# A change to a kernel

A Trainium2 kernel in raw Bass. Each change is traced through the code before it is run; then its result is given, and at the end why.

## The inputs

From the reference program:

~~~python
D_MODEL = 1024
BATCH = 1
SEQ = 1024
DEPTH = 1
DEC_BATCH = 8
DEC_SEQ = 1
PAST_LEN = 8192
PAGE_SIZE = 128
D_MIX = D_MODEL
D_HGRN = D_MIX // 2
D_S5 = D_MIX - D_HGRN
HGRN_HEAD_DIM = 128
HGRN_HEADS = D_HGRN // HGRN_HEAD_DIM
HGRN_CHUNK = 64
S5_GROUP_CH = 16
S5_GROUPS = D_S5 // S5_GROUP_CH
S5_STATE = 64
D_FF = ((8 * D_MODEL // 3 + 127) // 128) * 128
CONV_W = 3
D_IN_PROJ = 4 * D_HGRN + D_S5
ALPHA = (2 * DEPTH) ** 0.25
BETA = (8 * DEPTH) ** -0.25
LN_EPS = 1e-5
RMS_EPS = 1e-6
F_FLOOR = 1e-20
kernel_name = "hymba_hgrn2_s5_convffn_deepnorm_step"
~~~

The reference program's inputs, by name, type and shape:

~~~text
x_prompt: float32 [1, 1024, 1024]
x_sample: float32 [8, 1, 1024]
state_hgrn: float32 [1, 8, 4, 128, 128]
state_s5_re: float32 [1, 8, 32, 64]
state_s5_im: float32 [1, 8, 32, 64]
cache_ffn_conv: float32 [1, 8, 2, 5632]
w_in: float32 [1, 1024, 2560]
hgrn_lb_logits: float32 [1, 512]
hgrn_norm_g: float32 [1, 128]
s5_lambda_re: float32 [1, 32, 64]
s5_lambda_im: float32 [1, 32, 64]
s5_log_dt: float32 [1, 32]
s5_b_re: float32 [1, 32, 64, 16]
s5_b_im: float32 [1, 32, 64, 16]
s5_c_re: float32 [1, 32, 16, 64]
s5_c_im: float32 [1, 32, 16, 64]
s5_d: float32 [1, 512]
w_glu: float32 [1, 512, 512]
w_out: float32 [1, 1024, 1024]
ln1_g: float32 [1, 1024]
ln1_b: float32 [1, 1024]
w_ffn_up: float32 [1, 1024, 5632]
ffn_conv_w: float32 [1, 3, 5632]
ffn_conv_b: float32 [1, 5632]
w_ffn_down: float32 [1, 2816, 1024]
ln2_g: float32 [1, 1024]
ln2_b: float32 [1, 1024]
~~~

## The kernel

This version passes the check below. Parts that the changes do not touch are left out, as marked.

~~~python
import concourse.bass as bass
from concourse import mybir
from contextlib import ExitStack
F32 = mybir.dt.float32
F32R = mybir.dt.float32r
ALU = mybir.AluOpType
ACT = mybir.ActivationFunctionType
P = 128
D = 1024
KD = D // P
TP = 1024
NS = 8
T = TP + NS
NB = 3
CW = T // NB
# ... lines 16 to 43 left out
LEVELS = [1, 2, 4, 8, 16, 32, 64]
LAST = [(m, b) for m in range(2) for b in range(NB)] + [(m, b) for b in range(NB) for m in range(2, KD)]
HELD = 2 * NB
ACT_LEVEL = 6
HB = CH // 2
SB = CH // 4
LAST_BANKS = [3 * m + b for m, b in LAST[:HELD]]
# ... lines 51 to 61 stand in the diff
def unit_of(kind, h):
    return F_N + 3 * h + kind
DIRECT = (14, 15)
def rows_of(n):
    if n < GLU_N:
        return list(range(KD))
    if n < OUT_N:
# ... lines 69 to 91 left out
def order():
# ... lines 93 to 109 left out
    def run(step, h):
# ... lines 111 to 119 left out
        elif step in ("a+", "b+"):
            o.append(("hp_a", h + 1, "ab".index(step[0])))
# ... lines 122 to 231 left out
def bank_uses():
# ... lines 233 to 248 left out
    return {name: (i % 2, i // 2) for i, name in enumerate(names)}
# ... lines 250 to 266 left out
def stages():
    out = [("up", j) for j in range(PARTS[0][1])]
    for q, (j0, nk) in enumerate(PARTS[1:]):
# ... lines 270 to 272 left out
def slot(j, x):
    return 7 if x == "S4" and j % 2 else COMBOS.index(x)
# ... lines 275 to 280 left out
HI_COUNT = {w: i + 1 for i, w in enumerate(JOBS)}
LO_COUNT = {w: i + 1 for kinds in (("combo",), ("tile", "down", "last")) for i, w in enumerate(w for w in JOBS if w[0] in kinds)}
SUM_COUNT = {("combo", j, x): len(SUMS) * (j - PLAIN) + i + 1 for j in range(PLAIN, JT) for i, x in enumerate(SUMS)}
def group_count(j, name):
    return len(GROUPS) * (j - PLAIN) + [g for g, _ in GROUPS].index(name) + 1
def piece_count(j, name):
    return len(PIECES) * (j - PLAIN) + PIECES.index(name) + 1
def mix_count(j, name):
    return len(MIXES) * (j - PLAIN) + MIXES.index(name) + 1
def part_of(j):
    return max(q for q, (j0, _) in enumerate(PARTS) if j0 <= j)
# ... lines 292 to 310 left out
    before, user = {}, {}
# ... lines 312 to 334 left out
    def sync(self, token=None):
        token = token or self.last
        if token:
            self.eng.wait_ge(*token)
def layer(nc, xT, w_units, w_v, w_glu, w_out, w_up, w_dn, s5q, s5p, dskip, lbl, normg, lnp, convp, s0, cache_old,
          yT, hp, s5st, cache_new, hs, cache_row0):
    ctx = ExitStack()
    with ctx:
# ... lines 343 to 355 left out
        ones_ln = sb("ones_ln", [P, P])
# ... lines 357 to 359 left out
        psum = ctx.enter_context(nc.psum_tensor("psum", [P, 8, 512], F32))
# ... lines 361 to 418 left out
        R = sb("R", [P, KD, T])
# ... lines 420 to 428 left out
        RS = sb("RS", [P, T])
        sqacc = RS[:, 0:2 * CW].rearrange("p (i n) -> p i n", i=2)
# ... lines 431 to 436 left out
        hb = [sb(f"hb{i}", [P, T]) for i in range(2)]
# ... lines 438 to 445 left out
        def sems(names):
            return (sem(x) for x in names.split())
# ... lines 448 to 450 left out
        hi_done, lo_done = sems("hi_done lo_done")
# ... lines 452 to 454 left out
        act_own, dve_own, pool_own = sems("act_own dve_own pool_own")
        small_in, consts, dconsts = sems("small_in consts dconsts")
        xs_in, ks_out = sem("xs_in"), sem("ks_out")
        row_in = [sem(f"row_in{i}") for i in range(KD)]
        w0_in, w0_hi, w0_lo = sems("w0_in w0_hi w0_lo")
        x_hi, x_lo = sems("x_hi x_lo")
        wv_hi, wv_lo, x_used = sems("wv_hi wv_lo x_used")
        st_out = [sem(f"st_out{i}") for i in range(3)]
        prm_in, (lam_in, u_in, t_in) = two("prm_in"), sems("lam_in u_in t_in")
        param_asked, param_done = sems("param_asked param_done")
        wb_ready, ca_ready, k_ready = sems("wb_ready ca_ready k_ready")
        h5_ready, ys_out, s5_full, s5_out = sems("h5_ready ys_out s5_full s5_out")
        fq_in, (sg_in, s0_in, hp_saved, hs_saved) = two("fq_in"), sems("sg_in s0_in hp_saved hs_saved")
        sig_done, sg_done, kf_ready, qp_ready, lv_ready = sems("sig_done sg_done kf_ready qp_ready lv_ready")
        sf_ready, sq_ready, rms_e, o_full, o_out = sems("sf_ready sq_ready rms_e o_full o_out")
        vs_out, vb_in, sn_ready = sems("vs_out vb_in sn_ready")
        dg_used = sem("dg_used")
        ab_rows_in = [sem(f"ab_rows_in{i}") for i in range(HEADS)]
        g_hi, g_lo = sems("g_hi g_lo")
        z_ready, z_hi, z_lo, m_hi, m_lo = sems("z_ready z_hi z_lo m_hi m_lo")
        stage_in = [sem(f"stage_in{m}") for m in range(KD - 2)]
        wo_hi, wo_lo, out_done, out_evac = sems("wo_hi wo_lo out_done out_evac")
        acc1, mean1, xc1, sq1, sq1_low, sq_high = sems("acc1 mean1 xc1 sq1 sq1_low sq_high")
        sq1_all, sq2_all = sems("sq1_all sq2_all")
        var1, rstd1, t1, x1_hi, x1_lo, y_out = sems("var1 rstd1 t1 x1_hi x1_lo y_out")
        last_done, last_evac = sems("last_done last_evac")
# ... lines 481 to 487 stand in the diff
        w_hi, c_lo, w_lo, w_sum = sems("w_hi c_lo w_lo w_sum")
        tile_done, group_done, down_done, piece, mix = sems("tile_done group_done down_done piece mix")
        h_full = two("h_full")
        rs_out = [sem(f"rs_out{i}") for i in range(4)]
        down_evac = sem("down_evac")
        r_saved = two("r_saved")
        t_sum, t_hi, t_lo = sems("t_sum t_hi t_lo")
        block = ctx.enter_context(nc.Block())
        def banks(slot):
            return psum[:, 3 * slot:3 * slot + 3, 0:CW]
# ... lines 498 to 520 left out
        def blk(b):
            return slice(CW * b, CW * b + CW)
        def evacuated_last(m, b):
            return last_evac, LAST.index((m, b)) + 1
        def square(n):
            if n >= KD * (NB - 1) + SQ_SLOTS:
                return hb[1][:, blk(n % KD - SQ_SLOTS)]
# ... lines 528 to 533 stand in the diff
            i = int(x[2]) - 1
            return raw[int(x[1]) - 1][:, HW * i:HW * i + HW]
        def in_raw(n):
            return loaded[n % 2], 16 * (n // 2 + 1)
        def used(w):
            kind, j, x = w
            if kind == "combo":
# ... lines 541 to 544 left out
        def staged(m):
            return (RS[:, :], ub[0][:, 2:2 + T], ub[1][:, 2:2 + T], hb[1][:, :])[STAGE[m]]
# ... lines 547 to 565 left out
        def t_sums(x):
            return rows(R, *t_place(x))
        def t_low(x):
            return rows(TR, *t_place(x))
        def t_high(x):
            p = int(x[2])
            if x[:2] in ("T3", "T2"):
                return TH[:, 2 * p + ("T3", "T2").index(x[:2]), :, :]
# ... lines 574 to 579 left out
        def a_row(j):
            return RS[:, :] if j == held_row else hb[0][:, :]
# ... lines 582 to 590 left out
        def _(sp):
# ... lines 592 to 640 left out
            for step in ORDER:
# ... lines 642 to 668 left out
                elif kind == "hp_load":
# ... lines 670 to 673 left out
                    for i, dst in enumerate((FZ, Q)):
# ... lines 675 to 724 left out
                elif kind == "res_load":
# ... lines 726 to 728 left out
                    for m in range(KD):
                        sp.dma_start(R[:, m, :], xT[m]).then_inc(row_in[m], 16)
# ... lines 731 to 783 left out
            for b0, b1 in ((0, 2), (2, NB)):
                sp.wait_ge(x1_hi, KD * b1)
                for m in range(KD):
                    sp.dma_start(rscr[m][:, CW * b0:CW * b1], R[:, m, CW * b0:CW * b1]).then_inc(r_saved[b0 // 2], 16)
            for (kind, j), before, nxt in zip(STAGES[1:], STAGES, STAGES[2:] + [None]):
# ... lines 789 to 821 left out
                else:
# ... lines 823 to 827 left out
                    for m in range(KD):
                        if m >= 4:
                            weights_in(("last", j, m))
                        sp.dma_start(R[:, m, :], rscr[m]).then_inc(row_in[m], 16)
                    store_cache(JT - 1)
            for b in range(NB):
                for n, m in enumerate(range(KD) if b < END else END_ACT + END_DVE):
                    if b == END and m in END_DVE:
                        sp.wait_ge(y_last, END_DVE.index(m) + 1)
                    else:
                        sp.wait_ge(y_ready, KD * b + n + 1)
                    sp.dma_start(yT[m][:, blk(b)], R[:, m, blk(b)]).then_inc(y_out, 16)
# ... lines 840 to 846 left out
        def _(act):
# ... lines 848 to 877 left out
            for step in ORDER:
# ... lines 879 to 1005 left out
                elif kind == "mix":
# ... lines 1007 to 1010 left out
                    else:
                        b = step[2]
                        act.wait_ge(o_full, NB * c + b + 1)
                        me(act.activation(XH[:, c, blk(b)], O[:, blk(b)], ACT.Copy), m_hi)
                elif kind == "wv":
                    for k in range(KD):
                        act.wait_ge(row_in[k], 32)
                        me(act.activation(WVH[:, k, :], V[:, k, :], ACT.Copy), wv_hi)
                elif kind == "s5_param":
                    act.wait_ge(lam_in, 16)
                    me(act.activation(sm[:, 0, :], lam[:, 2, :], ACT.Exp), param_done)
                    act.wait_ge(param_asked, 2)
                    me(act.activation(sm[:, 2, :], sm[:, 1, :], ACT.Exp))
                    me(act.activation(sm[:, 3, :], sm[:, 1, :], ACT.Exp, scale=float(L)))
                    act.wait_ge(param_asked, 3)
                    me(act.activation(sm[:, 6:8, :], sm[:, 4:6, :], ACT.Sin), param_done)
            def square_used(n):
                b, m = n // KD, n % KD
                return (sq1_low, 4 * b + max(m, 1)) if m < 5 else (sq_high, 2 * b + max(m - 5, 1))
            def hi(w):
# ... lines 1031 to 1050 left out
                act.activation(dst, src, ACT.Copy).then_inc(w_hi, 1)
            def layer_norm1():
# ... lines 1053 to 1055 left out
                for b in range(NB):
                    for m in range(KD):
# ... lines 1058 to 1061 left out
                        me(act.activation(square(KD * b + m), R[:, m, blk(b)], ACT.Square), sq1)
# ... lines 1063 to 1069 left out
                    me(act.activation(hb[0][:, blk(b)], psum[:, 7, 0:CW], ACT.Ln, bias=eps_ln[:, :]))
                    me.sync()
                    me(act.activation(hb[0][:, blk(b)], hb[0][:, blk(b)], ACT.Exp, scale=-0.5), rstd1)
                    for m in range(KD):
                        act.wait_ge(t1, KD * b + m + 1)
                        r = R[:, m, blk(b)]
                        me(act.activation(r, r, ACT.Identity, scale=ln_sb[:, 0, m:m + 1], bias=ln_sb[:, 1, m:m + 1]))
                        me.sync()
                        me(act.activation(XH[:, m, blk(b)], r, ACT.Copy), x1_hi)
            layer_norm1()
            def evacuate_tile(j, s):
# ... lines 1081 to 1090 left out
                act.activation(b3(ub[s][:, 2:2 + T]), banks(s), ACT.Copy).then_inc(u_full, 1)
                act.activation(b3(hb[s][:, :]), banks(s), ACT.Identity, scale=cp[s][:, 2:3], bias=cp[s][:, 3:4]).then_inc(h_full[s], 1)
            def take(j, name, group, s, b, bank):
                act.wait_ge(group_done, group_count(j, group))
                act.wait_ge(conv_done, 2 * (j - 1) + s + 1)
                act.activation(ubq(s, b), psum[:, bank, 0:QW], ACT.Copy).then_inc(piece, 1)
            def tap(j, s):
# ... lines 1098 to 1105 left out
                act.activation(hb[s][:, :], ub[s][:, 2:2 + T], ACT.Identity, scale=cp[s][:, 2:3], bias=cp[s][:, 3:4]).then_inc(h_full[s], 1)
            def silu(j):
                act.wait_ge(conv_done, 2 * j + 2)
                act.activation(hb[1][:, :], hb[1][:, :], ACT.Silu).then_inc(silu_done, 1)
            def gated_hi(j):
# ... lines 1111 to 1114 left out
                act.activation(gated("H", j - PARTS[q][0]), a_row(j), ACT.Copy).then_inc(a_hi, 1)
            def high(x):
                act.wait_ge(t_sum, T_SUMS.index(x) + 1)
                if x[:2] in ("T1", "T4"):
                    act.wait_ge(tile_done, 2 * (PLAIN - 1))
                act.activation(t_high(x), t_sums(x), ACT.Copy).then_inc(t_hi, 1)
            for s in range(2):
                evacuate_tile(0, s)
            for (kind, j), before, nxt in zip(STAGES[1:], STAGES, STAGES[2:] + [None]):
# ... lines 1124 to 1206 left out
                else:
                    act.wait_ge(group_done, group_count(JT - 1, GROUPS[-1][0]))
                    gated_hi(held_row)
                    for m in range(2, KD):
# ... lines 1211 to 1215 left out
                        act.activation(XH[:, m, 0:n], raw[m % 2][:, 0:n], ACT.Copy).then_inc(w_hi, 1)
# ... lines 1217 to 1220 left out
            def squares(b):
                for i, m in enumerate(range(KD) if b < END else END_SQUARES):
                    if b == END and m >= SHIFT_OF:
                        act.wait_ge(*evacuated_last(m, b))
                    else:
                        act.wait_ge(xc2, KD * b + m + 1)
                    n = KD * b + i - SQ_SLOTS
                    if 0 <= n < KD * (NB - 1) and n % KD < 5:
                        act.wait_ge(sq_used, 4 * (n // KD) + max(n % KD, 1))
                    elif 0 <= n < KD * (NB - 1):
                        act.wait_ge(sq_high, 2 * (NB + n // KD) + max(n % KD - 5, 1))
                    me(act.activation(square(KD * b + i), R[:, m, blk(b)], ACT.Square), sq2)
            def inverse(b):
# ... lines 1234 to 1240 stand in the diff
            squares(0)
            inverse(0)
            for m in range(KD):
                act.wait_ge(t2, m + 1)
# ... lines 1245 to 1267 stand in the diff
            me = Lane(pool, pool_own)
            def split_lo(n, slot, width):
                pool.wait_ge(hi_done, n + 1)
                me(pool.tensor_tensor(wl[slot][:, 0:width], raw[slot][:, 0:width], wh[slot][:, 0:width].bitcast(F32), ALU.subtract), lo_done)
            me(pool.memset(ident[:, :], 0.0))
            me.sync()
            me(pool.affine_select(out=ident[:, :], in_=ident[:, :], compare_op=ALU.not_equal, fill=1.0, base=0,
# ... lines 1275 to 1281 left out
            me(pool.affine_select(out=wide_masks[:, 0, :], in_=wide_masks[:, 0, :], compare_op=ALU.not_equal, fill=1.0, base=0,
                                  pattern=[[-1, P]], channel_multiplier=1))
            for l, hh in enumerate(LEVELS[:ACT_LEVEL - 1]):
# ... lines 1285 to 1287 left out
                me(pool.affine_select(out=v, in_=v, compare_op=ALU.is_ge, fill=0.0, base=0,
                                      pattern=[[-2 * hh, P // (2 * hh)], [0, hh]], channel_multiplier=1))
                me.sync()
                me(pool.affine_select(out=v, in_=v, compare_op=ALU.is_ge, fill=0.0, base=hh - 1,
# ... lines 1292 to 1306 left out
            def add_squares_x1(b, m):
# ... lines 1308 to 1310 left out
                a = sqacc[:, 0, :]
                pool.tensor_tensor(a, square(KD * b) if m == 1 else a, square(KD * b + m), ALU.add).then_inc(sq1_low, 1)
            for b in range(NB):
                acc = hb[1][:, blk(b)]
                top = KD - 1 if b < NB - 1 else KD - 2
                for m in range(1, top + 1):
# ... lines 1317 to 1322 left out
                    summed = me(pool.tensor_tensor(acc, R[:, 0, blk(b)] if m == 1 else acc, R[:, m, blk(b)], ALU.add),
                                acc1 if m == top else None)
                    if b and m == 2:
# ... lines 1326 to 1328 left out
                        pool.wait_ge(sq_high, 2 * b)
                        pool.tensor_tensor(sqacc[:, 0, :], sqacc[:, 0, :], sqacc[:, 1, :], ALU.add).then_inc(sq1_all, 1)
            for k in range(1, 5):
                add_squares_x1(NB - 1, k)
            def lo(w):
# ... lines 1334 to 1341 left out
                pool.tensor_tensor(dst, src, high.bitcast(F32), ALU.subtract).then_inc(w_lo, 1)
# ... lines 1343 to 1349 left out
            def add_squares(b, m):
                pool.wait_ge(sq2, KD * b + m + 1)
                a = sqacc[:, 0, :]
                if m == 1 and b:
                    pool.wait_ge(var2, b)
                pool.tensor_tensor(a, square(KD * b) if m == 1 else a, square(KD * b + m), ALU.add).then_inc(sq_used, 1)
                pool.wait_ge(sq_used, 4 * b + m)
            for b in range(NB):
                acc = hb[1][:, blk(b)]
                top = (KD - 1, KD - 2, SHIFT_OF - 1)[b]
                for m in range(1, top + 1):
                    pool.wait_ge(*evacuated_last(m, b))
                    if m > 1:
                        me.sync(summed)
                    summed = me(pool.tensor_tensor(acc, R[:, 0, blk(b)] if m == 1 else acc, R[:, m, blk(b)], ALU.add),
                                racc2 if m == top else None)
                    if b and m == 3 - b:
                        for k in range(1, 5):
# ... lines 1368 to 1391 stand in the diff
        @block.tensor
        def _(pe):
            def product(slot, k, xh, xl, b, first, last):
                w_h, w_l = wh[slot][:, k * P:(k + 1) * P], wl[slot][:, k * P:(k + 1) * P]
                for p_, (w, x) in enumerate(((w_h, xh), (w_h, xl), (w_l, xh))):
                    ins = nc.tensor.matmul(psum[:, 3 * slot + b, 0:CW], w, x[:, k, blk(b)],
                                           start=(first and p_ == 0), stop=(last and p_ == 2))
                return ins
            def products(slot, k, xh, xl, first, last, needs=((), (), ())):
                w_h, w_l = wh[slot][:, k * P:(k + 1) * P], wl[slot][:, k * P:(k + 1) * P]
                for p_, (w, x) in enumerate(((w_h, xh), (w_h, xl), (w_l, xh))):
                    for event in needs[p_]:
                        pe.wait_ge(*event)
                    for b in range(NB):
                        ins = nc.tensor.matmul(psum[:, 3 * slot + b, 0:CW], w, x[:, k, CW * b:CW * b + CW],
# ... lines 1407 to 1416 left out
            def out_rows(i, rows):
                m, b = OUTS[i]
                for k in rows:
                    w_h, w_l = (w[m - 2][:, k * P:(k + 1) * P] for w in (WOH, WOL))
                    for p_, (w, x) in enumerate(((w_h, XH), (w_h, XL), (w_l, XH))):
                        last = nc.tensor.matmul(psum[:, out_bank(i), 0:CW], w, x[:, k, blk(b)],
# ... lines 1423 to 1428 left out
            for i in range(WARM):
                nc.tensor.matmul(psum[:, 5, 0:P], ones_rms[:, :], ones_ln[:, :], start=True, stop=True)
            for step in ORDER:
# ... lines 1432 to 1462 left out
                elif kind == "values":
# ... lines 1464 to 1467 left out
                    for k in range(KD):
# ... lines 1469 to 1475 left out
                        for p_, (x, w) in enumerate(((XH, WVH), (XH, WVL), (XL, WVH))):
# ... lines 1477 to 1498 left out
                elif kind == "s5_d":
# ... lines 1500 to 1502 left out
                    for q in (step[2],):
                        for i, x in enumerate(("re", "im")):
# ... lines 1505 to 1512 left out
                elif kind == "s5_y":
                    pe.wait_ge(h5_ready, c + 1)
                    pe.wait_ge(t_in, 16 * L * (c + 1))
                    for q in (step[2],):
# ... lines 1517 to 1519 left out
                        for n, pair in enumerate(pairs):
                            for e, g in enumerate(pair):
                                nc.tensor.matmul(o[n][e], TM[:, g, :], U[:, g, 0:NS + NL], start=(n == 0), stop=False, skip_group_check=True)
                        for n, pair in enumerate(pairs):
                            for i in range(2):
                                for e, g in enumerate(pair):
# ... lines 1526 to 1601 left out
                elif kind == "ms":
# ... lines 1603 to 1605 left out
                    u.done(nc.tensor.matmul(u.ps[:, 0:CW], ones_rms[:, :], KTQ[:, blk(b)], start=True, stop=True))
# ... lines 1607 to 1620 left out
            def mean_x1(b):
# ... lines 1622 to 1624 left out
                if b < NB - 1:
                    nc.tensor.matmul(psum[:, 6, 0:CW], ones_ln[:, :], hb[1][:, blk(b)], start=True, stop=True).then_inc(mean1, 1)
                    return
                nc.tensor.matmul(psum[:, 6, 0:CW], ones_ln[:, :], hb[1][:, blk(b)], start=True, stop=False)
                pe.wait_ge(out_evac, 6 * (b + 1))
                nc.tensor.matmul(psum[:, 6, 0:CW], ones_ln[:, :], R[:, KD - 1, blk(b)], start=False, stop=True).then_inc(mean1, 1)
            def variance_x1(b):
                if b < NB - 1:
# ... lines 1633 to 1635 left out
                    nc.tensor.matmul(psum[:, 7, 0:CW], ones_ln[:, :], sqacc[:, 0, :], start=True, stop=True).then_inc(var1, 1)
# ... lines 1637 to 1639 left out
                nc.tensor.matmul(psum[:, 7, 0:CW], ones_ln[:, :], sqacc[:, 0, :], start=True, stop=False)
                pe.wait_ge(sq_high, 2 * (b + 1))
                nc.tensor.matmul(psum[:, 7, 0:CW], ones_ln[:, :], sqacc[:, 1, :], start=False, stop=True).then_inc(var1, 1)
            for bank in range(2):
                pe.wait_ge(free[bank], sum(1 for b, k in USES.values() if b == bank))
            for i, (m, b) in enumerate(OUTS):
# ... lines 1646 to 1674 left out
            def three(bank, w, k, xh, xl, start, stop, go_on=False):
                w_h, w_l = w
                for p_, (a, x) in enumerate(((w_h, xh), (w_h, xl), (w_l, xh))):
                    ins = nc.tensor.matmul(psum[:, bank, 0:CW], a[:, k * P:(k + 1) * P], x, start=(start and p_ == 0), stop=(stop and p_ == 2),
# ... lines 1679 to 1696 left out
            def quarters(bank, w, k, xh, xl, start, stop, go_on):
                w_h, w_l = w
                for p_, (a, x) in enumerate(((w_h, xh), (w_h, xl), (w_l, xh))):
# ... lines 1700 to 1702 left out
            def up_pair(j, before):
                e = j - PLAIN
                for name, combo in GROUPS:
# ... lines 1706 to 1736 left out
                    if e == 0 and product_of in ("P4", "P5", "P6", "P7"):
                        x = {"P4": "T4", "P5": "T1", "P6": "T2", "P7": "T3"}[product_of] + name[2]
                        pe.wait_ge(t_lo, T_PARTS.index(x) + 1)
# ... lines 1740 to 1769 left out
            def group(i, ks):
                m, b = LAST[i]
                bank = LAST_BANKS[i % HELD]
                for k in ks:
                    r = slice(k * P, (k + 1) * P)
                    w_h, w_l = (wh[m][:, r], wl[m][:, r]) if m < 2 else (XH[:, m, r], XL[:, m, r])
                    for p_, (w, x) in enumerate(((w_h, "H"), (w_h, "L"), (w_l, "H"))):
                        last = nc.tensor.matmul(psum[:, bank, 0:CW], w, gated(x, k)[:, blk(b)],
# ... lines 1778 to 1780 left out
            def mean(b):
                pe.wait_ge(racc2, b + 1)
                if b:
                    pe.wait_ge(xc2, KD * b)
                if b == 0 or b == END:
                    nc.tensor.matmul(psum[:, 6, 0:CW], ones_ln[:, :], hb[1][:, blk(b)], start=True, stop=True).then_inc(mean2, 1)
                    return
                nc.tensor.matmul(psum[:, 6, 0:CW], ones_ln[:, :], hb[1][:, blk(b)], start=True, stop=False)
                pe.wait_ge(*evacuated_last(KD - 1, b))
                nc.tensor.matmul(psum[:, 6, 0:CW], ones_ln[:, :], R[:, KD - 1, blk(b)], start=False, stop=True).then_inc(mean2, 1)
# ... lines 1791 to 1797 stand in the diff
                if b == 0:
                    pe.wait_ge(*low_done(("last", q, m)))
                if i == 0:
                    pe.wait_ge(a_lo, held_row)
                    pe.wait_ge(mix, mix_count(JT - 1, "C111"))
                if i == NB:
# ... lines 1804 to 1809 left out
            for i in range(HELD, len(LAST)):
# ... lines 1811 to 1814 left out
                if (m, b) in ((2, 2), (5, 2), (6, 2)):
                    cut = 2 if m == 2 else NK
                    group(i, range(cut))
                    if m == 2:
                        mean(1)
                    elif m == 5:
                        variance(1)
                    else:
                        mean(END)
                    group(i, range(cut, nk))
                else:
                    group(i, range(nk))
                if (m, b) == (3, 1):
                    mean(0)
                elif (m, b) == (6, 1):
                    variance(0)
            for m in range(SHIFT_OF, KD):
# ... lines 1832 to 1842 stand in the diff
            TT, TS, STT = dve.tensor_tensor, dve.tensor_scalar, dve.scalar_tensor_tensor
            def use(name):
                b, k = USES[name]
                dve.wait_ge(fill[b], k + 1)
                return psum[:, 6 + b, :], (free[b], k + 1)
            me(dve.memset(ones_rms[:, :], 1.0 / P))
            me(dve.memset(ones_ln[:, :], 1.0 / D), dconsts)
# ... lines 1850 to 1858 left out
            def powers(A, top):
                m, n = 1, A.shape[2]
                while m < top:
# ... lines 1862 to 1867 left out
                    me(TT(A[:, 0, :, m + 1:m + 1 + w], u_[0][:, 0], u_[1][:, 1], ALU.subtract))
                    do(TT(A[:, 1, :, m + 1:m + 1 + w], u_[0][:, 1], u_[1][:, 0], ALU.add))
                    m *= 2
            def s5_angle():
# ... lines 1872 to 1877 left out
                do(TS(S(10), S(10), ROUND, None, ALU.subtract))
                do(STT(S(9), S(10), -TWO_PI_1, S(9), ALU.mult, ALU.add))
                do(STT(S(9), S(10), -TWO_PI_2, S(9), ALU.mult, ALU.add))
                do(STT(S(9), S(10), -TWO_PI_3, S(9), ALU.mult, ALU.add))
# ... lines 1882 to 1886 left out
            def s5_param():
# ... lines 1888 to 1906 left out
                do(TT(S(17), S(17), S(18), ALU.subtract))
# ... lines 1908 to 1910 left out
                for i in range(3):
# ... lines 1912 to 1915 left out
                    me(TT(ox, S(25), S(26), ALU.subtract))
# ... lines 1917 to 1919 left out
            def split(dst, src, hi):
                return TT(dst, src, hi.bitcast(F32), ALU.subtract)
# ... lines 1922 to 1932 left out
            me(TT(lbt[:, 1, :], lbt[:, 0, :], lbt[:, 0, :], ALU.subtract), param_asked)
# ... lines 1934 to 1938 left out
            me(TT(lb[:, :], lbt[:, 2, :], lbt[:, 2, :], ALU.subtract))
            me.sync()
            me(TS(oml[:, :], lb[:, :], -1.0, 1.0, ALU.mult, ALU.add))
            def s5_prep(c):
# ... lines 1943 to 1948 left out
                for i, (x, y) in enumerate(((bre, bim), (bim, bre))):
# ... lines 1950 to 1954 left out
                me(TT(bb[0][:, :, :], t0[0], t1[0], ALU.subtract))
# ... lines 1956 to 1961 left out
                do(TT(CA[0][:, :, :, :], u0, u1, ALU.subtract))
                me(TT(u0, bj(cre), bt(PWv[:, 1]), ALU.mult))
                do(TT(u1, bj(cim), bt(PWv[:, 0]), ALU.mult))
                do(STT(CA[1][:, :, :, :].rearrange("p r t j -> p (r t j)"), ta5[:, 0:PR * (L + 1) * 16], -1.0,
                       tb5[:, 0:PR * (L + 1) * 16], ALU.mult, ALU.subtract), ca_ready)
# ... lines 1967 to 1976 left out
                for i, op in ((0, ALU.subtract), (1, ALU.add)):
# ... lines 1978 to 1980 left out
            def s5_k(c):
                for q in range(2):
# ... lines 1983 to 1987 left out
                    do(STT(KS[:, q, 0:16], eye16[:, :], dk[:, c, q:q + 1], KS[:, q, 0:16], ALU.mult, ALU.add), k_ready)
# ... lines 1989 to 1992 left out
            def s5_d(c):
                r4 = slice(PR * c, PR * c + PR)
                for q in range(2):
# ... lines 1996 to 2010 left out
                    me(TT(G5[1][:, r2, :], x2, x3, ALU.subtract))
# ... lines 2012 to 2029 left out
                me(TT(H5[0][:, :, NS + 1:HC], G5[0][:, :, :], G5[1][:, :, :], ALU.subtract))
# ... lines 2031 to 2036 left out
                t4 = [x[:, 32 * i:32 * i + 32].rearrange("p (r b) -> p r b", b=NS) for i, x in enumerate((ta5, ta5, ta5, ta5))]
# ... lines 2038 to 2043 left out
                me(TT(t4[0], t4[0], t4[1], ALU.subtract))
# ... lines 2045 to 2206 left out
            def add_squares(b):
                a = sqacc[:, 1, :]
                for m in (6, 7):
                    dve.wait_ge(sq1, KD * b + m + 1)
                    if m > 6:
                        dve.wait_ge(sq_high, 2 * b + 1)
                    me(TT(a, square(KD * b + 5) if m == 6 else a, square(KD * b + m), ALU.add), sq_high)
            def scale_x1(b):
                def low(m):
                    dve.wait_ge(x1_hi, KD * b + m + 1)
                    me(TT(XL[:, m, blk(b)], R[:, m, blk(b)], XH[:, m, blk(b)].bitcast(F32), ALU.subtract), x1_lo)
                dve.wait_ge(rstd1, b + 1)
                for m in range(KD):
                    me(TT(R[:, m, blk(b)], R[:, m, blk(b)], hb[0][:, blk(b)], ALU.mult), t1)
                    if m >= LOW_AFTER:
                        low(m - LOW_AFTER)
                    if b < NB - 1 and m in (4, 7):
                        evacuate(OUTS.index((6 if m == 4 else 7, b + 1)))
# ... lines 2225 to 2229 left out
            for i, (m, b) in enumerate(OUTS):
# ... lines 2231 to 2249 left out
            def low(x):
                dve.wait_ge(t_hi, T_PARTS.index(x) + 1)
                dve.tensor_tensor(t_low(x), t_sums(x), t_high(x).bitcast(F32), ALU.subtract).then_inc(t_lo, 1)
            def combine_rows(p, part):
                b11, b12, b21, b22 = rows(R, 0, 2 * p), rows(R, 0, 2 * p + 1), rows(R, KH, 2 * p), rows(R, KH, 2 * p + 1)
                if part == 0:
                    dve.wait_ge(r_saved[p], 16 * KD)
                    combine(b11, b12, b11, ALU.subtract)
                    combine(b12, b22, b12, ALU.subtract)
                    return
                dve.wait_ge(t_sum, 4 * p + 1)
                combine(b22, b22, b11, ALU.subtract)
                dve.wait_ge(t_sum, 4 * p + 3)
                combine(b21, b21, b22, ALU.subtract)
            def add_up(j, x):
# ... lines 2265 to 2270 left out
                s2, s3 = half(WS, COMBOS.index("S2")), half(WS, COMBOS.index("S3"))
                if x == "S3":
                    for s in range(2):
                        dve.wait_ge(*in_raw(LOAD["up", j, s]))
                    a, b_, op = raw_half("A11"), raw_half("A21"), ALU.subtract
                elif x == "S2":
                    dve.wait_ge(w_sum, SUM_COUNT["combo", j, "S3"])
                    a, b_, op = raw_half("A22"), s3, ALU.subtract
                elif x == "S1":
                    a, b_, op = raw_half("A21"), raw_half("A22"), ALU.add
                else:
                    dve.wait_ge(w_sum, SUM_COUNT["combo", j, "S2"])
                    a, b_, op = raw_half("A12"), s2, ALU.subtract
                TT(dst, a, b_, op).then_inc(w_sum, 1)
            def low_up(j, x):
# ... lines 2286 to 2288 left out
                TT(half(wl, i), src, half(wh, i).bitcast(F32), ALU.subtract).then_inc(c_lo, 1)
            def gated_lo(j):
                dve.wait_ge(a_hi, j + 1)
                k = j - PARTS[part_of(j)][0]
                TT(gated("L", k), a_row(j), gated("H", k).bitcast(F32), ALU.subtract).then_inc(a_lo, 1)
            def conv(j, s):
# ... lines 2295 to 2297 left out
                h_, u_, w = hb[s], ub[s], cp[s]
                STT(h_[:, 0:TP], u_[:, 1:1 + TP], w[:, 1:2], h_[:, 0:TP], ALU.mult, ALU.add)
                STT(h_[:, TP:T], w[:, 12:20], w[:, 1:2], h_[:, TP:T], ALU.mult, ALU.add).then_inc(h0_ready, 1)
                dve.wait_ge(h0_ready, 2 * j + s + 1)
                STT(h_[:, 0:TP], u_[:, 0:TP], w[:, 0:1], h_[:, 0:TP], ALU.mult, ALU.add)
                STT(h_[:, TP:T], w[:, 4:12], w[:, 0:1], h_[:, TP:T], ALU.mult, ALU.add).then_inc(conv_done, 1)
            def gate(j):
# ... lines 2305 to 2307 left out
                TT(a_row(j), hb[0][:, :], hb[1][:, :], ALU.mult).then_inc(a_ready, 1)
# ... lines 2309 to 2322 left out
            for (kind, j), before, nxt in zip(STAGES[1:], STAGES, STAGES[2:] + [None]):
# ... lines 2324 to 2387 left out
                elif kind == "down":
                    conv(before[1], 1)
                    for m in range(KD):
# ... lines 2391 to 2393 left out
                        if j == 0:
                            STT(r, r, ALPHA, banks(m % 2), ALU.mult, ALU.add).then_inc(down_evac, 1)
# ... lines 2396 to 2415 left out
            def center(b):
                dve.wait_ge(mean2, b + 1)
                for m in range(KD):
                    dve.wait_ge(*evacuated_last(m, b))
                    me(TT(R[:, m, blk(b)], R[:, m, blk(b)], psum[:, 6, 0:CW], ALU.subtract), xc2)
            def add_last_squares(b):
                a = sqacc[:, 1, :]
                if b:
                    dve.wait_ge(var2, b)
                for m in (6, 7):
                    dve.wait_ge(sq2, KD * b + m + 1)
                    if m > 6:
                        dve.wait_ge(sq_high, 2 * (NB + b) + 1)
                    TT(a, square(KD * b + 5) if m == 6 else a, square(KD * b + m), ALU.add).then_inc(sq_high, 1)
            def scale(b, ms=range(KD)):
# ... lines 2431 to 2437 stand in the diff
            shifted = {}
            for i, (m, b) in enumerate(LAST):
                if (m, b) == (SHIFT_OF, END):
                    dve.wait_ge(mean2, NB)
                    for n in range(SHIFT_OF, KD):
# ... lines 2443 to 2449 stand in the diff
                    me.sync(shifted[m])
                dve.wait_ge(last_done, i + 1)
                dve.wait_ge(row_in[m], 64)
                me(TT(R[:, m, blk(b)], R[:, m, blk(b)], psum[:, LAST_BANKS[i % HELD], 0:CW], ALU.add), last_evac)
                if (m, b) == (3, 1):
                    center(0)
                elif (m, b) == (5, 1):
                    add_last_squares(0)
                elif (m, b) == (6, 1):
                    scale(0, range(3))
                elif (m, b) == (7, 1):
                    scale(0, range(3, KD))
                    center(1)
# ... lines 2463 to 2493 stand in the diff
         ((2 * JT, P, 2 + NS), "cache_new"), ((NS, HEADS, P, P), "hs"), ((NS, 2 * FF), "cache_row0")]
def _layout(x_prompt, x_sample, state_hgrn, state_s5_re, state_s5_im, cache_ffn_conv, w_in, hgrn_lb_logits, hgrn_norm_g,
            s5_lambda_re, s5_lambda_im, s5_log_dt, s5_b_re, s5_b_im, s5_c_re, s5_c_im, s5_d, w_glu, w_out, ln1_g, ln1_b,
            w_ffn_up, ffn_conv_w, ffn_conv_b, w_ffn_down, ln2_g, ln2_b):
    import numpy as np
    def tiles(w, kt, nt):
# ... lines 2500 to 2544 left out
~~~

## The check

Each version is built for the chip and then run in the instruction-level simulator with its race detector on. The run must end, and the outputs must be finite and agree with the reference within bounds. A version can fail by a data race, a semaphore race, a deadlock, NaN or inf, wrong values, a read of memory that it has not written, or a refusal by the build. The simulator fills memory that was never written with NaN and refuses most reads of bytes that still belong to an earlier tile.

## Change 1, to the kernel above

~~~diff
--- before.py
+++ after.py
@@ -51,11 +51,12 @@
 SQ_SLOTS = 6
 END = NB - 1
 SHIFT_OF = 6
-END_SQUARES = (6, 0, 1, 2, 3, 4, 5, 7)
+END_SQUARES = (6, 0, 1, 2, 3, 4, 7, 5)
+END_SUMMED = 5
 END_POOL = (0, 1)
 END_ACT = (2, 0, 3, 1, 4)
 END_DVE = (5, 6, 7)
-POOL_SCALED = (6, 7)
+LATE = (6, 7)
 LOW_AFTER = 2
 OUTS = [(m, b) for b in range(NB) for m in range(2, KD)]
 AHEAD = [*range(HEADS, KD), *range(HEADS - 1)]
@@ -481,7 +482,7 @@
         racc2, mean2, xc2, sq2, sq_used = sems("racc2 mean2 xc2 sq2 sq_used")
         var2, rstd2, t2, y_ready = sems("var2 rstd2 t2 y_ready")
         y_last = sem("y_last")
-        rest_act, t2_pool = sems("rest_act t2_pool")
+        rest_done, t2_pool = sems("rest_done t2_pool")
         cp_in, cache_out = two("cp_in"), two("cache_out")
         halo, u_full, h0_ready, conv_done, silu_done = sems("halo u_full h0_ready conv_done silu_done")
         a_ready, a_hi, a_lo = sems("a_ready a_hi a_lo")
@@ -528,6 +529,7 @@
             return ub[n % SQ_SLOTS // NB][:, blk(n % NB)]
         end_mean = hb[0][:, blk(0)]
         end_square = hb[1][:, blk(END)]
+        rstd = psum[:, 7, 0:CW]
         def half(buf, slot):
             return buf[slot // 2][:, HW * (slot % 2):HW * (slot % 2) + HW]
         def raw_half(x):
@@ -1234,7 +1236,9 @@
                 act.wait_ge(var2, b + 1)
                 me(act.activation(hb[0][:, blk(b)], psum[:, 7, 0:CW], ACT.Ln, bias=eps_ln[:, :]))
                 me.sync()
-                me(act.activation(hb[0][:, blk(b)], hb[0][:, blk(b)], ACT.Exp, scale=-0.5), rstd2)
+                me(act.activation(rstd, hb[0][:, blk(b)], ACT.Exp, scale=-0.5), rstd2)
+                if b == END:
+                    me(act.activation(hb[0][:, blk(b)], hb[0][:, blk(b)], ACT.Exp, scale=-0.5), rstd2)
             def affine(b, m):
                 me(act.activation(R[:, m, blk(b)], R[:, m, blk(b)], ACT.Identity,
                                   scale=ln_sb[:, 2, m:m + 1], bias=ln_sb[:, 3, m:m + 1]), y_ready)
@@ -1245,23 +1249,18 @@
                 affine(0, m)
             squares(1)
             inverse(1)
-            for m in range(KD - len(POOL_SCALED)):
+            for m in range(KD):
+                if m == LATE[0]:
+                    act.wait_ge(mean2, END)
+                    squares(END)
                 act.wait_ge(t2, KD + m + 1)
                 affine(1, m)
-            act.wait_ge(mean2, END)
-            squares(END)
-            act.wait_ge(mean2, NB + 1)
-            me(act.activation(end_square, psum[:, 0, 0:CW], ACT.Square), rest_act)
-            me(act.activation(end_mean, psum[:, 0, 0:CW], ACT.Copy), rest_act)
             inverse(END)
-            for i, m in enumerate(POOL_SCALED):
-                act.wait_ge(t2_pool, i + 1)
-                affine(1, m)
             for m in END_ACT:
                 if m in END_POOL:
-                    act.wait_ge(t2_pool, len(POOL_SCALED) + END_POOL.index(m) + 1)
+                    act.wait_ge(t2_pool, END_POOL.index(m) + 1)
                 else:
-                    act.wait_ge(t2, 2 * KD - len(POOL_SCALED) + m - len(END_POOL) + 1)
+                    act.wait_ge(t2, 2 * KD + m - len(END_POOL) + 1)
                 affine(END, m)
         @block.gpsimd
         def _(pool):
@@ -1368,24 +1367,20 @@
                             add_squares(b - 1, k)
                         pool.wait_ge(sq_high, 2 * (NB + b))
                         pool.tensor_tensor(sqacc[:, 0, :], sqacc[:, 0, :], sqacc[:, 1, :], ALU.add).then_inc(sq2_all, 1)
-            pool.wait_ge(rstd2, END)
-            for m in POOL_SCALED:
-                pool.wait_ge(xc2, KD + m + 1)
-                pool.tensor_tensor(R[:, m, blk(1)], R[:, m, blk(1)], hb[0][:, blk(1)], ALU.mult).then_inc(t2_pool, 1)
             pool.wait_ge(var2, END)
             a = sqacc[:, 0, :]
-            for i in range(1, 4):
+            for i in range(1, END_SUMMED):
                 pool.wait_ge(sq2, KD * END + i + 1)
                 if i > 1:
                     me.sync(summed)
                 summed = me(pool.tensor_tensor(a, square(KD * END) if i == 1 else a, square(KD * END + i), ALU.add),
-                            sq2_all if i == 3 else None)
-            pool.wait_ge(rest_act, 2)
+                            sq2_all if i == END_SUMMED - 1 else None)
+            pool.wait_ge(rest_done, 1)
             off = {}
             for m in END_POOL:
                 pool.wait_ge(xc2, KD * END + m + 1)
                 off[m] = me(pool.tensor_tensor(R[:, m, blk(END)], R[:, m, blk(END)], end_mean, ALU.subtract))
-            pool.wait_ge(rstd2, NB)
+            pool.wait_ge(rstd2, NB + 1)
             for m in END_POOL:
                 me.sync(off[m])
                 pool.tensor_tensor(R[:, m, blk(END)], R[:, m, blk(END)], hb[0][:, blk(END)], ALU.mult).then_inc(t2_pool, 1)
@@ -1791,7 +1786,7 @@
             def variance(b):
                 pe.wait_ge(sq2_all, b + 1)
                 if b:
-                    pe.wait_ge(rstd2, b)
+                    pe.wait_ge(t2, KD * b)
                 nc.tensor.matmul(psum[:, 7, 0:CW], ones_ln[:, :], sqacc[:, 0, :], start=True, stop=True).then_inc(var2, 1)
             for i in range(HELD):
                 m, b = LAST[i]
@@ -1832,11 +1827,14 @@
                 pe.wait_ge(*evacuated_last(m, END))
                 last = nc.tensor.matmul(psum[:, 0, 0:CW], ones_ln[:, :], R[:, m, blk(END)], start=(m == SHIFT_OF), stop=(m == KD - 1))
             last.then_inc(mean2, 1)
-            pe.wait_ge(rstd2, END)
-            pe.wait_ge(sq2_all, 3)
-            nc.tensor.matmul(psum[:, 7, 0:CW], ones_ln[:, :], sqacc[:, 0, :], start=True, stop=False)
-            pe.wait_ge(sq_high, 4 * NB + 2)
-            nc.tensor.matmul(psum[:, 7, 0:CW], ones_ln[:, :], sqacc[:, 1, :], start=False, stop=True).then_inc(var2, 1)
+            pe.wait_ge(t2, 2 * KD)
+            for n in range(END_SUMMED, KD):
+                pe.wait_ge(sq2, KD * END + n + 1)
+                nc.tensor.matmul(psum[:, 7, 0:CW], ones_ln[:, :], square(KD * END + n), start=(n == END_SUMMED), stop=False)
+            pe.wait_ge(rest_done, 2)
+            nc.tensor.matmul(psum[:, 7, 0:CW], ones_ln[:, :], end_square, start=False, stop=False)
+            pe.wait_ge(sq2_all, NB)
+            nc.tensor.matmul(psum[:, 7, 0:CW], ones_ln[:, :], sqacc[:, 0, :], start=False, stop=True).then_inc(var2, 1)
         @block.vector
         def _(dve):
             me = Lane(dve, dve_own)
@@ -2431,7 +2429,7 @@
                 dve.wait_ge(rstd2, b + 1)
                 for m in ms:
                     dve.wait_ge(xc2, KD * b + m + 1)
-                    me(TT(R[:, m, blk(b)], R[:, m, blk(b)], hb[0][:, blk(b)], ALU.mult), t2)
+                    me(TT(R[:, m, blk(b)], R[:, m, blk(b)], rstd, ALU.mult), t2)
             def shift(m, event=None):
                 r = R[:, m, blk(END)]
                 return me(STT(r, psum[:, 6, 0:CW], -KD / SHIFT_OF, r, ALU.mult, ALU.add), event)
@@ -2443,7 +2441,7 @@
                         dve.wait_ge(row_in[n], 64)
                         shifted[n] = shift(n)
                 if (m, b) == (KD - 1, END):
-                    for n in range(SHIFT_OF):
+                    for n in range(SHIFT_OF - 1):
                         dve.wait_ge(*evacuated_last(n, END))
                         shift(n, xc2)
                 if b == END and m >= SHIFT_OF:
@@ -2463,31 +2461,28 @@
                 elif (m, b) == (3, 2):
                     add_last_squares(1)
                 elif (m, b) == (5, 2):
-                    scale(1, range(KD - len(POOL_SCALED)))
-            a = sqacc[:, 1, :]
-            base = 2 * (NB + END)
-            dve.wait_ge(var2, END)
-            for n in range(3):
-                dve.wait_ge(sq2, KD * END + n + 6)
-                if n:
-                    dve.wait_ge(sq_high, base + n)
-                TT(a, a if n else square(KD * END + 4), square(KD * END + n + 5), ALU.add).then_inc(sq_high, 1)
-            dve.wait_ge(rest_act, 1)
-            dve.wait_ge(sq_high, base + 3)
-            STT(a, end_square, -float(KD), a, ALU.mult, ALU.add).then_inc(sq_high, 1)
+                    scale(1, range(LATE[0]))
+            dve.wait_ge(*evacuated_last(SHIFT_OF - 1, END))
+            shift(SHIFT_OF - 1, xc2)
+            scale(1, LATE)
+            dve.wait_ge(mean2, NB + 1)
+            mean = psum[:, 0, 0:CW]
+            me(dve.tensor_copy(end_mean, mean), rest_done)
+            me.sync()
+            me(STT(end_square, mean, -float(KD), end_mean, ALU.mult, ALU.mult), rest_done)
             later = [m for m in range(KD) if m not in END_POOL]
-            dve.wait_ge(rest_act, 2)
             off = {}
             for m in later:
+                dve.wait_ge(sq2, KD * END + END_SQUARES.index(m) + 1)
                 r = R[:, m, blk(END)]
-                off[m] = me(TT(r, r, end_mean, ALU.subtract))
+                off[m] = me(TT(r, r, mean, ALU.subtract))
             dve.wait_ge(rstd2, NB)
             for m in later:
                 me.sync(off[m])
                 r = R[:, m, blk(END)]
-                me(TT(r, r, hb[0][:, blk(END)], ALU.mult), t2)
+                me(TT(r, r, rstd, ALU.mult), t2)
             for m in END_DVE:
-                dve.wait_ge(t2, 2 * KD - len(POOL_SCALED) + later.index(m) + 1)
+                dve.wait_ge(t2, 2 * KD + later.index(m) + 1)
                 r = R[:, m, blk(END)]
                 me(TS(r, r, ln_sb[:, 2, m:m + 1], ln_sb[:, 3, m:m + 1], ALU.mult, ALU.add), y_last)
 _OUTS = [((KD, P, T), "yT"), ((HEADS, P, P), "hp"), ((HEADS, P, 2, PR, NS + 1), "s5st"),
~~~

### Trace

1. Hunks in order.
- Constants: END_SQUARES becomes (6,0,1,2,3,4,7,5), END_SUMMED=5, LATE=(6,7).
- Semaphore rest_act becomes rest_done.
- `rstd` names PSUM bank 7, columns 0:344.
- `inverse`: Exp now writes bank 7, and for END a second Exp writes hb[0] blk(2). Both increment rstd2.
- ACT tail: squares(END) sits inside the affine(1,m) loop, the copies of bank 0 are gone, and the t2 and t2_pool counts change.
- Pool: no scaling of rows 6 and 7 of block 1, and four adds instead of three. It waits on rest_done 1 and rstd2 4.
- PE: variance(1) waits on t2. The final variance reads three squares, end_square and sqacc[0] directly.
- DVE: scale reads bank 7, shift(5) moves after the loop, and the tail makes end_mean and end_square itself.

2. Square slots for END. `square(n)` puts n>=22 in hb[1] blk(0) and blk(1), the others in ub slot n%6.
- n=16..21 take slots 4,5,0,1,2,3; n=22 (m=7) and n=23 (m=5) take hb[1].
- Are the old contents consumed? i=0 waits sq_used>=6, i=1 waits 7, i=2 waits 8. i=3 and i=4 wait sq_high>=9, and i=5 waits 10.
- sq_high reaches 9 and 10 from `add_last_squares(1)`, whose TTs read squares 13,14 and then 15. The slots are free.
- hb[1] blk(0) and blk(1) were read by mean(0) and mean(1); `act.wait_ge(mean2, END)` stands before squares(END).

3. xc2 and ACT's waits. center(0) and center(1) give 16. Shifts 0..4 before (7,2) give 21, and shift(5) after the loop gives 22.
- ACT order: m=6 waits evacuation of (6,2), m=0..4 wait xc2 17..21, m=7 waits last_evac 24, m=5 waits xc2>=22. Each count names the right row.
- Does the DVE wait for ACT before shift(5)? From (6,2) through shift(5), its waits are on mean2>=3, row_in, last_done and its own evacuations and shifts, none on ACT's END squares. No cycle forms here.
- shift(5) reads bank 6. The last PE write there is mean(END), count 3, which was awaited at (6,2).

4. Bank 7, block 0 to block 1. ACT reads bank 7 in Ln into hb[0], syncs, then Exp writes bank 7 and increments rstd2 to 1.
- scale(0) waits rstd2>=1 and reads it; its eight TTs bring t2 to 8. variance(1) is `pe.wait_ge(t2, KD * b)`, so t2>=8, before the start=True matmul. No reader or ACT write remains.
- Could this wait stall? PE reaches it inside i=21. scale(0, 3..7) runs on DVE after evacuating i=17, whose group PE finished earlier, and needs variance(0), issued after i=16. It closes.
- The DVE next stops at (5,2) in scale(1, range(6)) for rstd2>=2. That needs variance(1), whose sq2_all 2 needs sq_high 10 from the DVE at (3,2), i=19. That comes earlier on the DVE, so there is no cycle.

5. Bank 7, block 1 to END. scale(1, range(6)) gives t2=14, and scale(1, LATE) gives 16.
- PE has `pe.wait_ge(t2, 2 * KD)` before its first write. scale(1, LATE) precedes the DVE's `dve.wait_ge(mean2, NB + 1)`, and PE increments mean2 to 4 before waiting for t2, so neither waits in a ring.
- ACT affine(1,0..5) needs t2 9..14, available from (5,2). Rows 6 and 7 need 15 and 16. y_ready keeps its order 9..16 for the stores.

6. Final variance matmuls. n=5,6,7 wait sq2>=22,23,24 and read squares 21,22,23, which are rows 4,7,5. start is true only at n=5.
- Then end_square after rest_done>=2, then sqacc[0] after sq2_all>=3 with stop=True. Pool sums n=16..20, rows 6,0,1,2,3. All eight rows are counted once.
- sq2_all: blocks 0 and 1 give 1 and 2, i==4 gives 3. Pool waits `var2, END` before overwriting sqacc[0], after variance(1) read it.
- Value: ones_ln is 1/1024 over 128 partitions, and end_square is -8·mean². 128·(-8)/1024 gives -mean², the required correction.

7. DVE mean work. PE writes bank 0 only after evacuated_last(6, END), which is later than i=18, the last group in bank 0.
- tensor_copy writes hb[0] blk(0). ACT's last use of it is Exp for block 0, awaited through rstd2 in scale(0).
- `me.sync()` precedes the STT. Its operands are PSUM `mean` and SBUF `end_mean`: one PSUM tensor input, which the Trainium skill's PSUM page allows on VectorE; of two, by that page, the chip reads the second as zeros.
- The output hb[1] blk(2) was read by mean(END), already ordered by mean2.
- Lane's body is partly left out; printed uses, such as `summed` with acc1, show that it accepts an event. rest_done is incremented by the DVE alone.

8. Subtraction against ACT's reads. Does the DVE overwrite R before ACT squares it?
- `dve.wait_ge(sq2, KD * END + END_SQUARES.index(m) + 1)` gives m=2:20, m=3:21, m=4:22, m=5:24, m=6:17, m=7:23, each exactly its square. PE's reads of rows 6 and 7 ended at mean2 4.
- Pool rows 0 and 1: Pool already waited sq2>=21, covering n=17 and n=18, and end_mean is covered by rest_done 1.

9. The second Exp. Both Exps read the Ln result after the sync; the second overwrites hb[0] blk(2), which the first read.
- Is that write-after-read ordered? ScalarE's queue is strict FIFO by the Trainium skill's PSUM page, and reads stream ahead of a later instruction's writes. Neither Exp reads the other's output. The Trainium skill does not state a same-engine write-after-read rule directly, so a small doubt stays.
- rstd2 becomes 3 then 4. The DVE waits 3 and reads bank 7, while ACT by then touches only hb[0]. Pool waits 4 and reads hb[0] blk(2).
- GpSimd touches no PSUM, which is why the copies exist. ScalarE's fp32 write to PSUM is legal.

10. Tail counts. later=[2..7] gives t2 17..22. ACT waits 16+m-1: m=2 waits 17, m=3 waits 18, m=4 waits 19. END_DVE m=5 waits 16+3+1=20, then 21 and 22. t2_pool is 1 and 2 for rows 0 and 1. All match. The old t2_pool and rest_act waits left together with their increments.

11. Weighing. No fault is met. The riskiest new access is ACT's rstd in bank 7 against PE's next variance, closed by `pe.wait_ge(t2, KD * b)` and `pe.wait_ge(t2, 2 * KD)`. Next comes R overwritten under ACT's squares, closed by the indexed sq2 wait. Remaining risk lies in the same-engine overwrite by the second Exp and in left-out lines. The forecast is that the version passes.

Verdict before the run: it passes the check (chance of passing: 88 in 100).

### Result

The version passed the check. It also gave the right result on a Trainium2 chip.

## Why change 1 passed

A near version was refused by the build:

~~~text
AssertionError: scalar_tensor_tensor: in0 and in1 cannot both be in PSUM; an instruction reads at most one non-scalar input from PSUM (copy one to SBUF first)
  line 2526, in kernel: layer(nc, *args)
  line 1838, in layer: @block.vector
  line 2470, in _: me(STT(end_square, mean, -float(KD), mean, ALU.mult, ALU.mult), rest_done)
~~~

From that version to this one:

~~~diff
--- before.py
+++ after.py
@@ -1376,5 +1376,5 @@
                 summed = me(pool.tensor_tensor(a, square(KD * END) if i == 1 else a, square(KD * END + i), ALU.add),
                             sq2_all if i == END_SUMMED - 1 else None)
-            pool.wait_ge(rest_done, 2)
+            pool.wait_ge(rest_done, 1)
             off = {}
             for m in END_POOL:
@@ -1832,5 +1832,5 @@
                 pe.wait_ge(sq2, KD * END + n + 1)
                 nc.tensor.matmul(psum[:, 7, 0:CW], ones_ln[:, :], square(KD * END + n), start=(n == END_SUMMED), stop=False)
-            pe.wait_ge(rest_done, 1)
+            pe.wait_ge(rest_done, 2)
             nc.tensor.matmul(psum[:, 7, 0:CW], ones_ln[:, :], end_square, start=False, stop=False)
             pe.wait_ge(sq2_all, NB)
@@ -2468,9 +2468,11 @@
             dve.wait_ge(mean2, NB + 1)
             mean = psum[:, 0, 0:CW]
-            me(STT(end_square, mean, -float(KD), mean, ALU.mult, ALU.mult), rest_done)
             me(dve.tensor_copy(end_mean, mean), rest_done)
+            me.sync()
+            me(STT(end_square, mean, -float(KD), end_mean, ALU.mult, ALU.mult), rest_done)
             later = [m for m in range(KD) if m not in END_POOL]
             off = {}
             for m in later:
+                dve.wait_ge(sq2, KD * END + END_SQUARES.index(m) + 1)
                 r = R[:, m, blk(END)]
                 off[m] = me(TT(r, r, mean, ALU.subtract))
~~~

The place that could most easily have broken is the mean correction, which moves from ScalarE to VectorE, so that VectorE now reads the mean from PSUM bank 0, as ScalarE did before. The quadratic term needs the mean twice, but a VectorE instruction may take only one tensor input from PSUM. That is stated by the PSUM skill page and by the build's message.

The near version wrote `STT(end_square, mean, -float(KD), mean, ...)`, with both tensor inputs in `psum[:, 0, 0:CW]`, and the message names that line. The passing version first copies `mean` to `end_mean` in SBUF, issues `me.sync()`, and passes `end_mean` as the second input. The order of the `rest_done` increments is swapped, so Pool waits for 1 (the copy) and PE for 2 (`end_square`).

The same hunk adds `dve.wait_ge(sq2, KD * END + END_SQUARES.index(m) + 1)`. Before the change, the DVE waited on `rest_act`, which ACT increments after `squares(END)`, so the squares were finished before R was shifted in place. In this version that indexed wait keeps the subtraction behind ACT's read. Its absence in the near version was not run, because the build stopped first.

Bank 7, now holding `rstd`, is kept from early overwriting by `pe.wait_ge(t2, KD * b)` and `pe.wait_ge(t2, 2 * KD)`.

The trace in hindsight. Step 7 decided the near version's point: one PSUM tensor, one SBUF tensor, with `me.sync()` between the copy and its use. Step 8 closed the in-place subtraction, and steps 4 and 5 bank 7. Recounted: `sq_used` 6, 7, 8 and `sq_high` 9, 9, 10; row waits 20, 21, 22, 24, 17, 23; `t2` 8, 16, then 17 to 22. Step 9 rested partly on an unsupported statement, that reads stream ahead of a later instruction's writes; the check accepted the second Exp, and the chip run gave the right result. Step 7 leaned on the left-out body of Lane, and the run fits its reading.

To carry over. When work on a PSUM value moves to VectorE, count the PSUM tensor inputs of each instruction, and check that a wait which went with the removed producer is replaced by one ordering the in-place write behind the reader.
